# A change to a kernel

A Trainium2 kernel in raw Bass. Each change is traced through the code before it is run; then its result is given, and at the end why.

## The inputs

From the reference program:

~~~python
D_MODEL = 1024
BATCH = 1
SEQ = 2048
DEPTH = 1
CHUNK = 64
N_META = 16
HEAD_DIM = 64
A_HEADS = 8
A_KV_HEADS = 2
A_WINDOW = 128
A_WINDOW_CHUNKS = A_WINDOW // CHUNK
B_HEADS = 8
B_KV_RANK = 128
IDX_HEADS = 8
IDX_DIM = 64
TOPK_MAX = 256
B_Q_BLOCK = 64
D_FF = -(-8 * D_MODEL // (3 * 256)) * 256
DEEPNORM_ALPHA = (2 * DEPTH) ** 0.25
DEEPNORM_BETA = (8 * DEPTH) ** -0.25
A_Q = A_HEADS * HEAD_DIM
A_KV = A_KV_HEADS * HEAD_DIM
B_Q = B_HEADS * HEAD_DIM
IN_COLS = (A_Q, A_KV, A_KV, B_Q, B_KV_RANK, IDX_HEADS * IDX_DIM, IDX_DIM, IDX_HEADS, 2 * D_MODEL)
IN_WIDTH = sum(IN_COLS)
kernel_name = "hybrid_swa_sink_dsa_gated_deepnorm"
_drawn_inputs = setup_inputs
def setup_inputs(seed: int = 0) -> dict:
    key = jax.random.key(seed)
    ks = jax.random.split(key, 24)
    def nrm(k, shape, scale):
        return jax.random.normal(k, shape, jnp.float32) * scale
    beta = DEEPNORM_BETA
    return {
        "x": nrm(ks[0], (BATCH, SEQ, D_MODEL), 1.0),
        "meta_tokens": nrm(ks[1], (N_META, D_MODEL), 1.0),
        "ln0_g": 1.0 + nrm(ks[2], (D_MODEL,), 0.02),
        "ln0_b": nrm(ks[3], (D_MODEL,), 0.02),
        "w_in": nrm(ks[4], (DEPTH, D_MODEL, IN_WIDTH), D_MODEL ** -0.5),
        "b_gate": nrm(ks[5], (DEPTH, 2 * D_MODEL), 0.02),
        "kv_norm_g": 1.0 + nrm(ks[6], (DEPTH, B_KV_RANK), 0.02),
        "w_uk": nrm(ks[7], (DEPTH, B_HEADS, B_KV_RANK, HEAD_DIM), B_KV_RANK ** -0.5),
        "w_uv": nrm(ks[8], (DEPTH, B_HEADS, B_KV_RANK, HEAD_DIM), B_KV_RANK ** -0.5),
        "k_idx_g": 1.0 + nrm(ks[9], (DEPTH, IDX_DIM), 0.02),
        "k_idx_b": nrm(ks[10], (DEPTH, IDX_DIM), 0.02),
        "sinks": nrm(ks[11], (DEPTH, A_HEADS), 0.5),
        "w_o_a": nrm(ks[12], (DEPTH, A_Q, D_MODEL), A_Q ** -0.5 * beta),
        "w_o_b": nrm(ks[13], (DEPTH, B_Q, D_MODEL), B_Q ** -0.5 * beta),
        "w_out": nrm(ks[14], (DEPTH, D_MODEL, D_MODEL), D_MODEL ** -0.5 * beta),
        "ln1_g": 1.0 + nrm(ks[15], (DEPTH, D_MODEL), 0.02),
        "ln1_b": nrm(ks[16], (DEPTH, D_MODEL), 0.02),
        "w_ff_gate": nrm(ks[17], (DEPTH, D_MODEL, D_FF), D_MODEL ** -0.5),
        "w_ff_up": nrm(ks[18], (DEPTH, D_MODEL, D_FF), D_MODEL ** -0.5),
        "w_ff_down": nrm(ks[19], (DEPTH, D_FF, D_MODEL), D_FF ** -0.5 * beta),
        "ln2_g": 1.0 + nrm(ks[20], (DEPTH, D_MODEL), 0.02),
        "ln2_b": nrm(ks[21], (DEPTH, D_MODEL), 0.02),
    }
def setup_inputs(seed=0):
    import zlib
    import numpy as np
    out = dict(_drawn_inputs(seed))
    spreads = {}
    factors = {'meta_tokens': 8.0,
     'b_gate': 8.0,
     'kv_norm_g': 8.0,
     'k_idx_g': 5.134,
     'k_idx_b': 6.364,
     'sinks': 8.0,
     'ln1_g': 2.748,
     'ln1_b': 2.729,
     'ln2_g': 2.953,
     'ln2_b': 2.749}
    for name, (base, spread) in spreads.items():
        noise = np.random.default_rng([zlib.crc32(name.encode()), seed]).standard_normal(out[name].shape)
        drawn = base * np.exp(spread * noise) if base else spread * noise
        out[name] = __import__('jax').numpy.asarray(drawn.astype(out[name].dtype))
    for name, factor in factors.items():
        out[name] = (out[name] * factor).astype(out[name].dtype)
    return out
~~~

## The kernel

This version passes the check below. Parts that the changes do not touch are left out, as marked.

~~~python
from contextlib import ExitStack
import concourse.bass as bass
from concourse import mybir
ALU = mybir.AluOpType
ACT = mybir.ActivationFunctionType
AX = mybir.AxisListType.X
F32 = mybir.dt.float32
F32R = mybir.dt.float32r
I32 = mybir.dt.int32
BF16 = mybir.dt.bfloat16
P = 128
D = 1024
KT = D // P
SEQ = 2048
# ... lines 15 to 17 left out
HEADS = 8
DH = 64
# ... lines 20 to 22 left out
GROUP = 512
# ... lines 24 to 29 left out
START = 1
MARK = -3e38
R_QA, R_KA, R_VA, R_QB, R_CB, R_QI, R_KI, R_WI, R_GATE = 0, 512, 640, 768, 1280, 1408, 1920, 1984, 2048
SPLIT_CHUNKS = 16
GATE_COL = 1992
FIRST_CHUNKS, KEY_CHUNKS = [4, 5, 10, 15, 11, 12, 13, 14], 4
WIN = 2 * CHUNK + CHUNK
WA = META + WIN
TINY, TOP = 2.0 ** -126, 3e38
MANTISSA = 23
EXPONENTS = [64, 32, 16, 8, 4, 2, 1]
ROUNDS = len(EXPONENTS) + 1 + MANTISSA
TILES = SEQ // P
STEPS = TILES * HEADS
# ... lines 44 to 51 stand in the diff
class Scope(ExitStack):
    def __init__(self, nc, tag):
        super().__init__()
        self.nc, self.tag, self.all_sems = nc, tag, []
    def sb(self, name, shape, dt=F32):
        return self.enter_context(self.nc.sbuf_tensor(f"{self.tag}_{name}", shape, dt))
    def ps(self, name, shape):
        return self.enter_context(self.nc.psum_tensor(f"{self.tag}_{name}", shape, F32))
    def sem(self, name):
        self.all_sems.append(self.enter_context(self.nc.semaphore(f"{self.tag}_{name}")))
        return self.all_sems[-1]
    def begin(self, sp):
        for sem in self.all_sems:
            sp.sem_inc(sem, START)
    def sems(self, name, n=2):
        return [self.sem(f"{name}{i}") for i in range(n)]
def matmul3(pe, out, lhs_hi, lhs_lo, rhs_hi, rhs_lo, start, stop):
    pe.matmul(out, lhs_lo, rhs_hi, start=start, stop=False)
    pe.matmul(out, lhs_hi, rhs_hi, start=False, stop=False)
    return pe.matmul(out, lhs_hi, rhs_lo, start=False, stop=stop)
def make_identity(nc, pool, ident, ready):
    pool.memset(ident[:, :], 0.0)
    pool.drain()
    pool.affine_select(out=ident[:, :], in_=ident[:, :], compare_op=ALU.not_equal, fill=1.0, base=0,
                       pattern=[[-1, P]], channel_multiplier=1).then_inc(ready, 1)
def width(t):
    return META + P * (t + 1)
def blocks(t):
    many = -(-width(t) // 1024)
# ... lines 81 to 95 stand in the diff
        index = width(m // HEADS) + 200 if 0 <= m < STEPS else 0
        tally = 2 * width(2 * q + 2) + 600 if q >= 0 and 2 * q + 2 < TILES else 0
# ... lines 98 to 113 stand in the diff
FIRST_OF_LOAD = {k: min(u for u, x in enumerate(UNITS) if x[2] == k) for k in range(len(LOADS))}
LAST_OF_LOAD = {k: max(u for u, x in enumerate(UNITS) if x[2] == k) for k in range(len(LOADS))}
LAST_OF_GROUP = {g: max(u for u, x in enumerate(UNITS) if x[1] == g) for g in range(NG)}
UNIT_STEPS = unit_steps()
def units_in(n):
    return UNIT_STEPS.get(n, [])
def project_and_select(nc, x, meta_tokens, ln0_g, ln0_b, w_in, b_gate, kv_norm_g, k_idx_g, k_idx_b, h0, proj, v_nat, h_kept, c_kept, dist_kept):
    c_nat_kept, c_hi_kept, c_lo_kept = c_kept
    with Scope(nc, "pj") as s:
        h_hi, h_lo = [s.sb(f"h_hi{u}", [P, KT, GROUP], F32R) for u in range(2)], [s.sb(f"h_lo{u}", [P, KT, GROUP], F32R) for u in range(2)]
        ident = s.sb("ident", [P, P])
        half = s.sb("half", [P, 2])
        raw = [s.sb(f"raw{u}", [P, KT, P]) for u in range(2)]
        id_ready = s.sem("id_ready")
# ... lines 128 to 131 left out
        of_search = (s.sem("iota_ready"), s.sem("wi_loaded"), s.sem("wi_ready"), s.sem("widx_ready"), s.sem("qi_loaded"), s.sem("qi_hi"), s.sem("qi_lo"),
                     s.sem("idx_ready"), s.sem("rel_ready"), s.sem("rel_free"), s.sem("idx_done"), s.sems("count_ready"), s.sems("sign_ready"),
                     s.sems("cand_ready"), s.sems("kth_ready"), s.sem("fix_ready"), s.sem("fix_counted"), s.sem("dist_ready"), s.sem("dist_stored"))
# ... lines 135 to 137 left out
        with Scope(nc, "ln") as a:
# ... lines 139 to 176 left out
            with nc.Block() as block:
                @block.sync
                def _(sp):
# ... lines 180 to 207 left out
                    done = 0
                    for i in range(NT):
# ... lines 210 to 218 left out
                        if i >= 2:
                            for _ in sums_behind(i - 2):
                                store_sum(done)
                                done += 1
# ... lines 223 to 226 left out
                    for k in range(done, len(SUMS)):
# ... lines 228 to 234 left out
                def _(pool):
# ... lines 236 to 243 left out
                    def add_shift(i):
                        n = TOKENS[i][1]
                        pool.wait_ge(scaled, i + 1 + START)
                        pool.tensor_tensor(hb[i % 3][0:n, :], hb[i % 3][0:n, :], shift[0:n, :], ALU.add).then_inc(h_ready, 1)
# ... lines 248 to 258 left out
                def _(dve):
                    def statistics(i):
# ... lines 261 to 269 left out
                        dve.tensor_scalar(var_eps[u][0:n, :], mean_var[u][0:n, 1:2], 1e-5, None, ALU.add).then_inc(var_ready, 1)
# ... lines 271 to 288 left out
                def _(pe):
# ... lines 290 to 309 left out
                    done = 0
                    for i in range(NT):
                        turn(i)
                        for _ in sums_behind(i):
                            sums(done)
                            done += 1
                    for k in range(done, len(SUMS)):
                        sums(k)
                @block.scalar
                def _(act):
# ... lines 320 to 322 left out
                    def scale(i):
# ... lines 324 to 326 left out
                        act.activation(hb[i % 3][0:n, :], hb[i % 3][0:n, :], ACT.Copy, scale=rstd[u][0:n, :]).then_inc(scaled, 1)
# ... lines 328 to 342 left out
                    done = 0
                    for i in range(NT):
                        scale(i)
# ... lines 346 to 349 left out
                        if i >= 2:
                            for _ in sums_behind(i - 2):
                                copy_sum(done)
                                done += 1
                    high_part(NT - 1)
                    for k in range(done, len(SUMS)):
                        copy_sum(k)
            done_with = a.all_sems
        with Scope(nc, "se") as a:
            w_hi, w_lo = [a.sb(f"w_hi{u}", [P, KT, P], F32R) for u in range(2)], [a.sb(f"w_lo{u}", [P, KT, P], F32R) for u in range(2)]
            row = [a.sb(f"row{v}", [P, GROUP]) for v in range(3)]
            bias, bias_rows = a.sb("bias", [P, SPLIT_CHUNKS]), a.sb("bias_rows", [SPLIT_CHUNKS, P])
# ... lines 362 to 366 left out
            cn, kn, vn = [a.sb(f"cn{u}", [P, P]) for u in range(2)], [a.sb(f"kn{u}", [P, 2, DH]) for u in range(2)], a.sb("vn", [P, P])
            ch, cl = [a.sb(f"ch{u}", [P, P], F32R) for u in range(2)], [a.sb(f"cl{u}", [P, P], F32R) for u in range(2)]
            query_key = a.sb("query_key", [P, L])
            qi = a.sb("qi", [P, HEADS, P])
            qi_2 = [a.sb(f"qi_2{u}", [P, HEADS, P], F32R) for u in range(2)]
            w_idx = a.sb("w_idx", [P, TILES, HEADS])
            dist = a.sb("dist", [P, L])
            score = [a.sb("score0", [P, 2, L - 2 * P]), a.sb("score1", [P, 2, L])]
            ints = score[1][:, 0, :].bitcast(I32)
            rel = [a.sb(f"rel{u}", [P, WIDEST]) for u in range(RELS)]
            greater, equal = a.sb("greater", [P, L], BF16), a.sb("equal", [P, L], BF16)
            junk_v, junk_s = a.sb("junk_v", [P, L], BF16), a.sb("junk_s", [P, L], BF16)
            wi_all = dist[0:HEADS, 0:SEQ]
            undo = a.sb("undo", [P, 2])
# ... lines 381 to 386 stand in the diff
            acc = [a.ps(f"acc{u}", [P, GROUP]) for u in range(2)]
            nat, back = a.ps("nat", [P, 512]), a.ps("back", [P, 512])
            big_i = [a.ps(f"big_i{u}", [P, 1024]) for u in range(2)]
            (w_loaded, hi_ready, lo_ready, acc_ready, acc_copied, stored, h_loaded, g_loaded, key_loaded, nat_ready, square_ready, var_ready,
             rstd_ready, norm_ready, back_ready, key_hi, key_lo, v_stored, n_stored, c_stored) = of_units
            (iota_ready, wi_loaded, wi_ready, widx_ready, qi_loaded, qi_hi, qi_lo, idx_ready, rel_ready, rel_free, idx_done, count_ready,
             sign_ready, cand_ready, kth_ready, fix_ready, fix_counted, dist_ready, dist_stored) = of_search
            KEY_TILES = [(j, min(P, L - j)) for j in range(0, L, P)]
            NK = len(KEY_TILES)
            def cuts(t):
                many = 1 if width(t) < 400 else max(2, len(blocks(t)))
                size = -(-width(t) // many // META) * META
                return [(a, min(size, width(t) - a)) for a in range(0, width(t), size)]
            idx_at = {item: i for i, item in enumerate((m, b) for m in range(STEPS) for b in range(len(cuts(m // HEADS))))}
            def index_blocks(m):
                return len(cuts(m // HEADS)) if 0 <= m < STEPS else 0
# ... lines 403 to 413 left out
            def one(tile, c):
                return tile[:, c:c + 1]
# ... lines 416 to 421 left out
            with nc.Block() as block:
                @block.sync
                def _(sp):
# ... lines 425 to 450 left out
                    def store_row(u):
                        chunk, g, k = UNITS[u]
# ... lines 453 to 472 left out
                    for n in range(FIRST_STEP, LAST_STEP + 1):
                        m = n + IDX_AHEAD
                        for u in units_in(n):
                            chunk, g, k = UNITS[u]
# ... lines 477 to 493 left out
                    store_row(len(UNITS) - 1)
                    for v in range(3):
                        sp.wait_ge(stored[v], 16 * len(range(v, len(UNITS), 3)) + START)
# ... lines 497 to 502 left out
                def _(pool):
                    pool.iota(ints, pattern=[[-1, L]], base=META, channel_multiplier=1).then_inc(iota_ready, 1)
                    for e in range(MANTISSA):
                        pool.memset(one(powers, e), 2.0 ** -(e + 1))
# ... lines 507 to 515 left out
                    def low_parts(n, quarters):
                        for u in units_in(n):
                            k = UNITS[u][2]
                            if u == LAST_OF_LOAD[k] and k + 2 < len(LOADS):
                                low_part(k + 2, quarters)
# ... lines 521 to 523 left out
                        pool.tensor_tensor(rstd[0:rows, :], var_eps[0:rows, :], half[0:rows, :], ALU.pow).then_inc(rstd_ready, 1)
                    def low_index(t):
                        pool.drain()
                        pool.wait_ge(qi_hi, t + 1 + START)
                        pool.tensor_tensor(qi_2[t % 2][DH:P, :, :], qi[DH:P, :, :], f32(qi_2[t % 2][DH:P, :, :]), ALU.subtract).then_inc(qi_lo, 1)
                        pool.drain()
                    def orient(q, c):
                        w = width(2 * q + c)
                        pool.wait_ge(count_ready[c], (ROUNDS + 1) * (q - 1) + 1 + START)
                        pool.tensor_scalar(one(sign, c), one(count, c), float(2 * TOPK - w if c else TOPK), 2.0, ALU.is_ge, ALU.mult)
                        pool.memset(one(cand, c), -1.0 if c else 1.0)
                        pool.drain()
                        pool.tensor_scalar(one(sign, c), one(sign, c), -1.0, None, ALU.add)
                        pool.drain()
# ... lines 538 to 546 stand in the diff
                            pool.tensor_scalar(one(step, c), one(count, c), one(wanted, c), up - down, ALU.is_ge, ALU.mult)
                            pool.drain()
                            pool.tensor_scalar(one(cand, c), one(step, c), down, one(cand, c), ALU.add, ALU.mult).then_inc(cand_ready[c], 1)
                        elif r == len(EXPONENTS):
                            pool.tensor_scalar(one(step, c), one(count, c), one(wanted, c), 0.5, ALU.is_ge, ALU.mult)
                            pool.drain()
                            pool.tensor_scalar(one(cand, c), one(step, c), 0.5, one(cand, c), ALU.add, ALU.mult)
                            pool.drain()
                            pool.tensor_scalar(one(cand, c), one(cand, c), -TINY if c else TINY, one(cand, c), ALU.is_le if c else ALU.is_ge, ALU.mult)
                            pool.drain()
                            pool.tensor_scalar(steps[:, c, :], powers[:, :], one(cand, c), None, ALU.mult)
# ... lines 558 to 563 stand in the diff
                            pool.drain()
                            if i < MANTISSA - 1:
                                pool.tensor_tensor(one(cand, c), one(base, c), one(step, c), ALU.add).then_inc(cand_ready[c], 1)
                                pool.drain()
                                after = min(i + 2, MANTISSA - 1)
                                pool.tensor_tensor(one(base, c), one(cand, c), steps[:, c, after:after + 1], ALU.subtract)
                            else:
                                pool.tensor_tensor(one(kth, c), one(base, c), one(step, c), ALU.add)
                        pool.drain()
                    def settle_a(q):
                        pool.tensor_scalar(one(undo, 0), one(sign, 0), 1.0, None, ALU.mult)
                        pool.tensor_tensor(one(kth, 0), one(kth, 0), one(sign, 0), ALU.mult)
                        pool.drain()
                        pool.sem_inc(kth_ready[0], 1)
                    def settle_first(q):
                        pool.tensor_scalar(one(undo, 1), one(sign, 1), 1.0, None, ALU.mult)
                        pool.tensor_scalar(one(kth, 1), one(kth, 1), -1.0, None, ALU.mult)
                        pool.drain()
                        pool.tensor_tensor(fix_cand[:, :], one(kth, 1), steps[:, 1, MANTISSA - 1:MANTISSA], ALU.subtract).then_inc(fix_ready, 1)
                        w = width(2 * q + 1)
                        pool.tensor_scalar(one(wanted, 1), one(wanted, 1), 0.5, (w + 1) * 0.5, ALU.mult, ALU.add)
                        pool.drain()
                    def settle_second(q):
                        pool.wait_ge(fix_counted, q + START)
                        pool.tensor_scalar(one(step, 1), fix_count[:, :], one(wanted, 1), steps[:, 1, MANTISSA - 1:MANTISSA], ALU.is_ge, ALU.mult)
                        pool.drain()
                        pool.tensor_tensor(one(kth, 1), one(kth, 1), one(step, 1), ALU.subtract)
                        pool.drain()
                        pool.tensor_tensor(one(kth, 1), one(kth, 1), one(sign, 1), ALU.mult).then_inc(kth_ready[1], 1)
                        pool.drain()
                    def part_a(n, half):
# ... lines 595 to 597 left out
                        elif q:
                            judge(q, 0, r)
                            if r == ROUNDS - 1:
                                settle_a(q)
                    def part_b(n, half):
                        q, r = search_b(n, half)
                        if n >= 0 and n % (2 * HEADS) == 0 and half == 0 and n:
                            settle_second(n // (2 * HEADS))
                        if q and r < 0:
                            orient(q, 1)
                        elif q:
                            judge(q, 1, r)
                            if r == ROUNDS - 1:
                                settle_first(q)
                    low_part(0)
                    low_part(1)
                    low_index(0)
                    for n in range(FIRST_STEP, LAST_STEP + 1):
                        m = n + IDX_AHEAD
                        for u in units_in(n - 1):
# ... lines 618 to 630 stand in the diff
                def _(pe):
                    def turn_keys(j):
                        n = KEY_TILES[j][1]
                        pe.wait_ge(key_loaded, 48 * (j + 1) + START)
                        pe.wait_ge(norm_ready, j + START)
                        pe.wait_ge(square_ready, j + START)
                        pe.transpose(nat[0:n, 0:P], cin[:, 0:n], ident[:, :])
                        pe.transpose(nat[0:n, 2 * P:2 * P + DH], kin[:, 0:n], ident[0:DH, 0:DH])
                        pe.transpose(nat[0:n, P:2 * P], vin[:, 0:n], ident[:, :]).then_inc(nat_ready, 1)
                    def turn_back(j):
                        n = KEY_TILES[j][1]
                        pe.wait_ge(norm_ready, j + 1 + START)
                        pe.wait_ge(key_lo, j + START)
                        pe.transpose(back[:, 0:n], cn[j % 2][0:n, :], ident[0:n, 0:n])
                        pe.transpose(back[:, P:P + n], kn[j % 2][0:n, :, :].rearrange("p a d -> p (a d)"), ident[0:n, 0:n]).then_inc(back_ready, 1)
                    def unit(u):
                        chunk, g, k = UNITS[u]
# ... lines 648 to 676 left out
                    for n in range(FIRST_STEP, LAST_STEP + 1):
                        m = n + IDX_AHEAD + 2
                        for b in range(index_blocks(m)):
                            index(m, b)
                        for u in units_in(n):
# ... lines 682 to 687 left out
                def _(act):
# ... lines 689 to 695 left out
                    def evacuate(u):
                        chunk, g, k = UNITS[u]
                        act.wait_ge(acc_ready, u + 1 + START)
                        if u >= 3:
                            act.wait_ge(stored[u % 3], 16 * (u // 3) + START)
                        if chunk < SPLIT_CHUNKS:
                            act.activation(row[u % 3][:, :], acc[u % 2][:, :], ACT.Copy).then_inc(acc_copied, 1)
                        else:
                            at = chunk - SPLIT_CHUNKS
                            act.activation(row[u % 3][:, :], acc[u % 2][:, :], ACT.Sigmoid, bias=bias[:, at:at + 1]).then_inc(acc_copied, 1)
# ... lines 706 to 724 left out
                    def rectify(m, b):
                        i = idx_at[m, b]
                        wb = cuts(m // HEADS)[b][1]
                        act.wait_ge(idx_ready, i + 1 + START)
                        if i >= RELS:
                            act.wait_ge(rel_free, i - RELS + 1 + START)
                        act.activation(rel[i % RELS][:, 0:wb], big_i[i % 2][:, 0:wb], ACT.Relu).then_inc(rel_ready, 1)
                    def orient(q):
                        t = 2 * q + 1
                        act.wait_ge(idx_done, t + 1 + START)
                        act.wait_ge(fix_ready, q - 1 + START)
                        act.activation(junk_s[:, 0:width(t)], score_of(t), ACT.Sign, accum_out=one(count, 1)).then_inc(count_ready[1], 1)
                    def flip(q):
                        t = 2 * q + 1
                        act.wait_ge(sign_ready[1], q + START)
# ... lines 740 to 747 stand in the diff
                        if q and r < 0:
                            orient(q)
                        elif q:
                            if r == 0:
                                flip(q)
                            tally(q, r)
                    high_part(0)
                    high_part(1)
                    act.wait_ge(wi_ready, 1 + START)
                    act.activation(w_idx[:, :, :], back[:, 0:TILES * HEADS].rearrange("p (t h) -> p t h", h=HEADS), ACT.Copy,
                                   scale=HEADS ** -0.5 * DH ** -0.5)
                    act.activation(bias[:, :], back[:, P:P + SPLIT_CHUNKS], ACT.Copy)
                    act.drain()
                    act.sem_inc(widx_ready, 1)
                    high_index(0)
                    for n in range(FIRST_STEP, LAST_STEP + 1):
                        m = n + IDX_AHEAD
# ... lines 765 to 787 stand in the diff
                        n = KEY_TILES[j][1]
                        dve.wait_ge(square_ready, j + 1 + START)
                        dve.bn_stats(stats[0:n, :], nat[0:n, 2 * P:2 * P + DH])
                        dve.drain()
                        dve.bn_aggr(mean_var[0:n, :], stats[0:n, :])
                        dve.drain()
                        dve.tensor_scalar(var_eps[0:n, 1:2], mean_var[0:n, 1:2], 1e-5, None, ALU.add)
                        dve.tensor_scalar(var_eps[0:n, 0:1], square[0:n, :], 1.0 / P, 1e-6, ALU.mult, ALU.add)
                        dve.drain()
                        dve.sem_inc(var_ready, 1)
                        dve.wait_ge(rstd_ready, j + 1 + START)
                        if j >= 2:
                            dve.wait_ge(n_stored[j % 2], 16 * (j // 2) + START)
                        if j >= 2:
# ... lines 802 to 807 left out
                        dve.tensor_tensor(kn[j % 2][0:n, 0, :], kn[j % 2][0:n, 1, :], kb[0:n, :], ALU.add)
# ... lines 809 to 815 left out
                    def sum_index(m, b):
# ... lines 817 to 823 left out
                        else:
                            dve.scalar_tensor_tensor(out=out, in0=rel[i % RELS][:, 0:wb], scalar=w_idx[:, t, h:h + 1], in1=out,
                                                     op0=ALU.mult, op1=ALU.add).then_inc(rel_free, 1)
# ... lines 827 to 831 left out
                    def orient(q):
                        dve.wait_ge(kth_ready[0], q - 1 + START)
                        dve.tensor_scalar(junk_v[:, 0:width(2 * q)], score_of(2 * q), 0.0, None, ALU.is_ge, ALU.add, accum_out=one(count, 0)).then_inc(count_ready[0], 1)
                    def flip(q):
                        dve.wait_ge(sign_ready[0], q + START)
                        dve.tensor_scalar(score_of(2 * q), score_of(2 * q), one(sign, 0), None, ALU.mult)
                        dve.drain()
                    def tally(q, r):
                        t = 2 * q
                        dve.wait_ge(cand_ready[0], ROUNDS * (q - 1) + r + 1 + START)
                        dve.tensor_scalar(junk_v[:, 0:width(t)], score_of(t), one(cand, 0), None, ALU.is_ge, ALU.add,
                                          accum_out=one(count, 0)).then_inc(count_ready[0], 1)
                    def tally_fix(q):
                        t = 2 * q + 1
                        dve.wait_ge(fix_ready, q + START)
                        dve.tensor_scalar(greater[:, 0:width(t)], score_of(t), fix_cand[:, :], None, ALU.is_ge, ALU.add,
                                          accum_out=fix_count[:, :]).then_inc(fix_counted, 1)
                    def restore(t):
                        c, x = t % 2, score_of(t)
                        dve.wait_ge(kth_ready[c], t // 2 + START)
                        dve.tensor_scalar(x, x, one(undo, c), None, ALU.mult)
                        dve.drain()
                    def mark_above(t):
                        c, w, x = t % 2, width(t), score_of(t)
                        dve.tensor_scalar(greater[:, 0:w], x, one(kth, c), None, ALU.is_gt, ALU.add, accum_out=one(above, c))
                        dve.drain()
                    def mark_equal(t):
                        c, w, x = t % 2, width(t), score_of(t)
                        dve.tensor_scalar(equal[:, 0:w], x, one(kth, c), None, ALU.is_equal)
                        dve.tensor_scalar(one(left, c), one(above, c), -1.0, float(TOPK), ALU.mult, ALU.add)
                        dve.drain()
                    def number_equal(t):
                        c, w, x = t % 2, width(t), score_of(t)
                        dve.tensor_tensor_scan(x, equal[:, 0:w], equal[:, 0:w], 0.0, ALU.add, ALU.max)
                        dve.drain()
                    def choose(t):
                        c, w, x = t % 2, width(t), score_of(t)
                        dve.scalar_tensor_tensor(out=equal[:, 0:w], in0=x, scalar=one(left, c), in1=equal[:, 0:w], op0=ALU.is_le, op1=ALU.mult)
                        dve.drain()
                    def join(t):
                        w = width(t)
                        dve.tensor_tensor(equal[:, 0:w], equal[:, 0:w], greater[:, 0:w], ALU.add)
# ... lines 874 to 880 left out
                    def first_pair():
# ... lines 882 to 889 left out
                        dve.tensor_scalar(one(kth, 1), eights[:, 2, 0:1], -1.0, None, ALU.mult)
# ... lines 891 to 917 left out
                    def distances(t):
# ... lines 919 to 922 left out
                        dve.scalar_tensor_tensor(out=dist[:, 0:w], in0=query_key[:, 0:w], scalar=float(P * t), in1=hidden[:, 0:w], op0=ALU.add, op1=ALU.max)
# ... lines 924 to 928 left out
                    def part_a(n, half):
                        q, r = search_a(n, half)
                        if q and r < 0:
                            orient(q)
                        elif q:
                            if r == 0:
                                flip(q)
                            tally(q, r)
                    dve.wait_ge(iota_ready, 1 + START)
                    dve.tensor_copy(query_key[:, :], ints)
                    dve.drain()
                    dve.wait_ge(widx_ready, 1 + START)
                    dve.wait_ge(g_loaded, 48 + START)
                    for n in range(FIRST_STEP, LAST_STEP + 1):
                        m = n + IDX_AHEAD
# ... lines 944 to 950 stand in the diff
                            if u < NK:
                                normalize(u)
                        t, at = selected(n)
                        if t:
                            select(t, at, 0)
                        for b in range(index_blocks(m))[:1]:
                            sum_index(m, b)
                        part_a(n, 1)
                        for b in range(index_blocks(m))[1:]:
                            sum_index(m, b)
                        if index_blocks(m) and m % HEADS == HEADS - 1:
                            hide(m // HEADS)
                        if t:
# ... lines 964 to 968 left out
def attention(nc, proj, v_nat, w_uk, w_uv, sinks, attn, c_kept, dist_kept):
    c_nat_kept, c_hi_kept, c_lo_kept = c_kept
    with Scope(nc, "at") as s:
# ... lines 972 to 1027 left out
        def log_blocks(n):
            return len(blocks(n // HEADS)) if n < STEPS else 0
        turn_order, log_order = [], [("log", n, b) for n in range(2) for b in range(log_blocks(n))] + [("log", 2, 0)]
        for n in range(STEPS):
            t, h = divmod(n, HEADS)
            turn_order += transposed_in(n)[0] + transposed_in(n)[1]
            if h == 1:
                log_order.append(("window", t, 0))
            log_order += [("log", n + 2, b) for b in range(1, log_blocks(n + 2))[:1]]
            if h == 1:
                log_order.append(("window", t, 1))
            log_order += [("log", n + 2, b) for b in range(2, log_blocks(n + 2))]
            if n + 3 < STEPS:
                log_order.append(("log", n + 3, 0))
        turn_order += [("out", TILES - 1, 0), ("out", TILES - 1, 1)]
        turn_at = {item: divmod(i, 2)[::-1] for i, item in enumerate(turn_order)}
        pt_at = {item: divmod(i, PT)[::-1] for i, item in enumerate(x for x in turn_order if x[0] != "out")}
        log_at = {item: i for i, item in enumerate(log_order)}
        misc_order = [("absorbed", 0, 0), ("absorbed", 0, 1)]
        for t in range(TILES):
            misc_order += [("product_b", t - 1)] * (t > 0) + [("absorbed", t + 1, 0), ("absorbed", t + 1, 1)] * (t + 1 < TILES)
            misc_order.append(("product_a", t))
        misc_order.append(("product_b", TILES - 1))
        misc_at = {item: i for i, item in enumerate(misc_order)}
        def of_parity(tile, n):
            return tile[:, :, :].rearrange("p (j e) q -> p j e q", e=2)[:, :, n, :]
        with nc.Block() as block:
# ... lines 1055 to 1118 left out
            def _(pool):
# ... lines 1120 to 1143 left out
                def divisor_a(t):
                    pool.wait_ge(exp_a, 4 * (t + 1) + START)
                    pool.tensor_tensor(rden_a[:, :], den_a[:, :], sink_e[:, :], ALU.add).then_inc(sink_used, 1)
# ... lines 1147 to 1154 left out
                for n in range(STEPS):
# ... lines 1156 to 1170 left out
            def _(pe):
# ... lines 1172 to 1208 left out
                def transpose(item):
# ... lines 1210 to 1213 left out
                    elif f == 0:
# ... lines 1215 to 1220 left out
                    else:
                        for m, (a, rows) in enumerate(fours(n // HEADS)[f]):
                            last = pe.transpose(turn[u][0:rows, m * P:m * P + P], u_b[n % 3][:, a:a + rows], ident[:, :])
                    last.then_inc(turn_ready[u], 1)
                def weigh(item):
# ... lines 1226 to 1240 left out
                    else:
                        w = width(n // HEADS)
                        for m, (a, rows) in enumerate(fours(n // HEADS)[f]):
# ... lines 1244 to 1267 left out
                for n in range(STEPS):
# ... lines 1269 to 1304 left out
                    if n + 3 < STEPS:
                        logits(n + 3, 0)
                for item in transposed_in(STEPS - 1)[1]:
# ... lines 1308 to 1312 left out
            def _(act):
# ... lines 1314 to 1320 left out
                def latent_exp(n):
# ... lines 1322 to 1324 left out
                    act.activation(u_b[n % 3][:, 0:width(t)], u_b[n % 3][:, 0:width(t)], ACT.Exp, bias=min_b[:, c, len(blocks(t)) - 1:len(blocks(t))],
                                   scale=-1.0, accum_out=den_b[:, c:c + 1]).then_inc(p_ready, 1)
                def window_exp(t, n):
# ... lines 1328 to 1330 left out
                    for h in (2 * n, 2 * n + 1):
                        last = act.activation(u_a[:, h, :], u_a[:, h, :], ACT.Exp, bias=bias_a[:, h:h + 1], scale=2.0 ** -(h + 1),
                                              accum_out=den_a[:, h:h + 1])
                    last.then_inc(exp_a, 1)
                def evacuate(item):
                    u, k = turn_at[item]
                    v, kv = pt_at[item]
                    kind, n, f = item
                    four = fours(n // HEADS)[f] if kind == "latent" else [(0, WH)] * 4
                    rows, many = four[0][1], len(four)
                    act.wait_ge(turn_ready[u], k + 1 + START)
                    act.wait_ge(pt_free[v], kv + START)
                    act.activation(p_t[v][0:rows, 0:many, :], turn[u][0:rows, 0:many * P].rearrange("p (m q) -> p m q", m=many),
                                   ACT.Copy).then_inc(turn_free[u], 1)
# ... lines 1345 to 1364 left out
                for n in range(STEPS):
                    t, h = divmod(n, HEADS)
                    turned = transposed_in(n)
                    for item in turned[0][:2]:
                        store(item[2], item[1]) if item[0] == "out" else evacuate(item)
                    for item in turned[0][2:]:
                        store(item[2], item[1]) if item[0] == "out" else evacuate(item)
# ... lines 1372 to 1377 left out
                    if n + 1 < STEPS:
                        latent_exp(n + 1)
                    for item in turned[1][:2]:
                        evacuate(item)
                    for item in turned[1][2:]:
                        evacuate(item)
# ... lines 1384 to 1388 left out
                evacuate_context(STEPS - 1)
# ... lines 1390 to 1393 left out
            def _(dve):
# ... lines 1395 to 1411 left out
                def latent(n, b):
# ... lines 1413 to 1424 left out
                    dve.tensor_tensor_reduce(u_b[n % 3][:, a0:a0 + wb], big_l[i % 2][:, 0:wb], dist[t % 2][:, a0:a0 + wb], 2.0 ** -(h + 1),
                                             min_b[:, c, b - 1:b] if b else TOP, ALU.add, ALU.min, min_b[:, c, b:b + 1]).then_inc(log_free, 1)
# ... lines 1427 to 1433 left out
                def window(t, n):
                    if n == 0:
# ... lines 1436 to 1438 left out
                        dve.tensor_scalar(dist_a[:, 0:META], ints[:, 0:META], float(P * t), None, ALU.add)
# ... lines 1440 to 1463 left out
                for n in range(STEPS):
                    t, h = divmod(n, HEADS)
                    if n + 2 < STEPS:
# ... lines 1467 to 1479 left out
def mix_and_ffn(nc, proj, attn, h0, h1_turned_d, h1_nat, w_o_a, w_o_b, w_out, ln1_g, ln1_b, w_gate, w_up, w_down, ln2_g, ln2_b, out):
    with Scope(nc, "ff") as s:
# ... lines 1482 to 1494 left out
        part_a, part_b = s.sb("part_a", [P, GROUP]), s.sb("part_b", [P, GROUP])
        mixed = [s.sb(f"mixed{u}", [P, GROUP]) for u in range(2)]
        silu, feature = [part_a, part_b], mixed[0]
# ... lines 1498 to 1525 left out
        order = []
        for g in range(NG):
            for n in range(KT):
                order.append((n % 2, ("mix", g, n)))
                if g and 1 <= n <= TPG:
                    order.append((2 + (n - 1) % 2, ("turn", g - 1, n - 1)))
            order += [(a, ("sum", g, a)) for a in range(TPG)]
        order += [(a, ("turn", NG - 1, a)) for a in range(TPG)]
        pair_at = {}
        for a in range(TPG):
            for i, item in enumerate(x for p, x in order if p == a):
                pair_at[item] = (a, i)
        FREED1 = [sum(p == a for p, _ in order) for a in range(TPG)]
        def piece(tile, k):
            return tile[:, bass.ds(k, 1), :].rearrange("p a c -> p (a c)")
        with nc.Block() as block:
            @block.sync
            def _(sp):
# ... lines 1544 to 1566 left out
                for n, v in enumerate((ln1_g, ln1_b)):
# ... lines 1568 to 1620 left out
            def _(act):
# ... lines 1622 to 1625 left out
                def high_block(g, b):
                    if b < 2 * KT:
                        high_part(b % 2, use1(g, b), loaded1(g, b))
                    elif g + 1 < NG:
# ... lines 1630 to 1721 left out
                for j in range(NG):
                    for i in range(3):
# ... lines 1724 to 1726 left out
                        elif i == 2:
                            act.wait_ge(h1_ready, TPG * NG + START)
                            for n, v in enumerate((ln2_g, ln2_b)):
# ... lines 1730 to 1763 left out
            def _(dve):
# ... lines 1765 to 1767 left out
                def mix(g, n):
# ... lines 1769 to 1773 left out
                    dve.tensor_tensor(part_b[:, :], bank[:, 2 * pair + 1, :], gates[u][:, 1, :], ALU.mult)
# ... lines 1775 to 1779 left out
                    dve.tensor_tensor(mixed[u][:, :], part_a[:, :], part_b[:, :], ALU.add).then_inc(mix_ready, 1)
                    dve.drain()
                def add(tile, a):
                    for b in range(2):
                        last = dve.scalar_tensor_tensor(out=tile[:, a, b * 512:b * 512 + 512], in0=tile[:, a, b * 512:b * 512 + 512],
                                                        scalar=ALPHA, in1=bank[:, 2 * a + b, :], op0=ALU.mult, op1=ALU.add)
                    last.then_inc(pair_free[a], 1)
                    dve.drain()
                def add1(g):
                    dve.wait_ge(h0_loaded, 16 * (g + 1) + START)
                    for a in range(TPG):
                        dve.wait_ge(sums_ready, TPG * g + a + 1 + START)
                        add(resid[g % 2], a)
                def normalize(stage, tile, a, done):
# ... lines 1794 to 1798 left out
                    dve.tensor_scalar(var_eps[:, a:a + 1], mean_var[:, a, 1:2], 1e-5, None, ALU.add).then_inc(var_ready, 1)
# ... lines 1800 to 1803 left out
                    dve.scalar_tensor_tensor(out=tile[:, a, :], in0=tile[:, a, :], scalar=rstd[:, a:a + 1], in1=ln[1][:, :],
                                             op0=ALU.mult, op1=ALU.add).then_inc(done, 1)
# ... lines 1806 to 1835 left out
                for a in range(TPG):
                    dve.wait_ge(sums_ready, TPG * last + a + 1 + START)
                    add(resid[last % 2], a)
# ... lines 1839 to 1849 left out
                def add2(j):
                    if j:
                        dve.wait_ge(resid_loaded, 16 * j + START)
                    for a in range(TPG):
                        dve.wait_ge(sums_ready, TPG * (NG + j) + a + 1 + START)
                        add(resid[(j + 1) % 2], a)
# ... lines 1856 to 1876 left out
            def _(pe):
# ... lines 1878 to 1880 left out
                def turned(dst, u, first, count, hi, lo, hi_first, waits=None):
                    for c in range(count):
# ... lines 1883 to 1885 left out
                        last = matmul3(pe, dst, w_hi[u][:, w], w_lo[u][:, w], hi[:, hi_first + c, :], lo[:, hi_first + c, :],
                                       c == 0, c == count - 1)
# ... lines 1888 to 1894 left out
                def natural(u, first, last_one, hi, lo, at, order=range(TPG), free=None):
                    for a in order:
# ... lines 1897 to 1953 left out
def build(nc, x, meta_tokens, ln0_g, ln0_b, w_in, b_gate, kv_norm_g, w_uk, w_uv, k_idx_g, k_idx_b, sinks, w_o_a, w_o_b,
# ... lines 1955 to 1960 left out
    c_kept = (nc.dram_tensor("c_nat_kept", (L, P), F32, kind="Internal").ap(), nc.dram_tensor("c_hi_kept", (P, L), F32, kind="Internal").ap(),
              nc.dram_tensor("c_lo_kept", (P, L), F32, kind="Internal").ap())
# ... lines 1963 to 1973 left out
def kernel(**inputs):
# ... lines 1975 to 1979 left out
    for name in _INS:
        a = np.ascontiguousarray(inputs[name])
        arrays[f"in_{name}"] = a
        args.append(nc.dram_tensor(f"in_{name}", a.shape, mybir.dt.from_np(a.dtype), kind="ExternalInput").ap())
    args.append(nc.dram_tensor("out_0", (1, SEQ, D), F32, kind="ExternalOutput").ap())
# ... lines 1985 to 1987 left out
~~~

## The check

Each version is built for the chip and then run in the instruction-level simulator with its race detector on. The run must end, and the outputs must be finite and agree with the reference within bounds. A version can fail by a data race, a semaphore race, a deadlock, NaN or inf, wrong values, a read of memory that it has not written, or a refusal by the build. The simulator fills memory that was never written with NaN and refuses most reads of bytes that still belong to an earlier tile.

## Change 1, to the kernel above

~~~diff
--- before.py
+++ after.py
@@ -44,8 +44,8 @@
 WH = WA // 2
 PT = 4
 IDX_AHEAD = 4 * HEADS
-FIRST_STEP, LAST_STEP = -IDX_AHEAD - 5, STEPS - HEADS - 1
-SINGLES = 5
+FIRST_STEP, LAST_STEP = -IDX_AHEAD - 6, STEPS - HEADS - 1
+RELOAD_STEPS = 3
 WIDEST, RELS = 976, 3
 def f32(ap):
     return ap.bitcast(F32)
@@ -81,15 +81,8 @@
     size = -(-width(t) // many // META) * META
     return [(a, min(size, width(t) - a)) for a in range(0, width(t), size)]
 def unit_order():
-    paired, single = OTHERS[:-SINGLES], OTHERS[-SINGLES:]
-    order = [(c, g) for c in paired for g in (2, 3)] + [(c, 2) for c in single] + [(c, 3) for c in single]
-    order += [(c, 0) for c in OTHERS[:SINGLES]] + [(c, 1) for c in OTHERS[:SINGLES]] + [(c, g) for c in OTHERS[SINGLES:] for g in (0, 1)]
-    loads, units = [], []
-    for i, (c, g) in enumerate(order):
-        if i == 0 or order[i - 1][0] != c:
-            loads.append(c)
-        units.append((c, g, len(loads) - 1))
-    return units, loads
+    units = [(c, g, k) for k, c in enumerate(OTHERS) for g in (2, 3)]
+    return units + [(c, g, len(OTHERS) + k) for k, c in enumerate(OTHERS) for g in (0, 1)], 2 * OTHERS
 def unit_steps():
     def columns(n):
         m, (t, h), (q, at) = n + IDX_AHEAD, divmod(n, HEADS), divmod(n + HEADS, 2 * HEADS)
@@ -98,16 +91,19 @@
         chosen = [1, 2, 1, 2, 1, 1, 1, 0][h] * width(t + 1) if 0 < t < TILES - 1 else 0
         return 200 + 1.2 * index + tally + chosen
     steps, lead, passed, total = {}, -FIRST_STEP - IDX_AHEAD, 0, sum(columns(n) for n in range(-IDX_AHEAD, LAST_STEP + 1))
-    done = 0
+    done = half_done = 0
     for n in range(FIRST_STEP, LAST_STEP + 1):
         passed += columns(n) if n >= -IDX_AHEAD else 0
-        due = n - FIRST_STEP + 1 if n < -IDX_AHEAD else lead + (len(UNITS) - lead) * passed / total + 0.01
-        m = n + IDX_AHEAD + 3
+        due = n - FIRST_STEP + 1 if n < -IDX_AHEAD else lead + (len(UNITS) - lead) * passed / total + 0.01 + (n >= LAST_STEP - 8)
+        m = n + IDX_AHEAD + 4
         if m >= 0 and m % HEADS == 0 and m < STEPS:
             due = max(due, m // HEADS + 3)
-        many = min(int(due), len(UNITS)) - done
+        many = min(int(due) - done, 1, len(UNITS) - done)
+        if done == len(UNITS) // 2 and n <= half_done + RELOAD_STEPS:
+            many = 0
         steps[n] = list(range(done, done + many))
         done += many
+        half_done = n if many and done == len(UNITS) // 2 else half_done
     return steps
 OTHERS = [0, 1, 2, 3, 6, 7, 8, 9] + list(range(SPLIT_CHUNKS, 2 * SPLIT_CHUNKS))
 UNITS, LOADS = unit_order()
@@ -381,6 +377,7 @@
             count, wanted, sign = a.sb("count", [P, 2]), a.sb("wanted", [P, 2]), a.sb("sign", [P, 2])
             step, base, cand = a.sb("step", [P, 2]), a.sb("base", [P, 2]), a.sb("cand", [P, 2])
             kth, fix_count, fix_cand = a.sb("kth", [P, 2]), a.sb("fix_count", [P, 1]), a.sb("fix_cand", [P, 1])
+            limit, verdict = a.sb("limit", [P, 1]), a.sb("verdict", [P, 1])
             above, left = a.sb("above", [P, 2]), a.sb("left", [P, 2])
             powers, steps = a.sb("powers", [P, MANTISSA]), a.sb("steps", [P, 2, MANTISSA])
             eights = a.sb("eights", [P, 3, 8])
@@ -538,9 +535,14 @@
                         span = 2 * TOPK - 1 - w
                         pool.tensor_scalar(one(wanted, c), one(sign, c), float(span if c else span * 0.5), 0.0 if c else (w + 1) * 0.5, ALU.mult, ALU.add)
                         pool.drain()
+                        if c:
+                            pool.tensor_scalar(limit[:, :], one(wanted, c), -1.0, 0.5, ALU.mult, ALU.add)
+                            pool.drain()
                         pool.sem_inc(sign_ready[c], 1)
                         pool.sem_inc(cand_ready[c], 1)
                     def judge(q, c, r):
+                        if c and len(EXPONENTS) < r < ROUNDS - 1:
+                            return
                         pool.wait_ge(count_ready[c], (ROUNDS + 1) * (q - 1) + 2 + r + START)
                         if r < len(EXPONENTS):
                             up, down = 2.0 ** EXPONENTS[r], 2.0 ** -EXPONENTS[r]
@@ -558,6 +560,12 @@
                             pool.drain()
                             pool.tensor_tensor(one(base, c), one(cand, c), steps[:, c, 1:2], ALU.add)
                             pool.tensor_tensor(one(cand, c), one(cand, c), steps[:, c, 0:1], ALU.add).then_inc(cand_ready[c], 1)
+                        elif c:
+                            pool.tensor_scalar(one(step, c), one(count, c), one(wanted, c), -1.0, ALU.is_ge, ALU.add)
+                            pool.drain()
+                            pool.tensor_tensor(one(step, c), one(step, c), steps[:, c, MANTISSA - 1:MANTISSA], ALU.mult)
+                            pool.drain()
+                            pool.tensor_tensor(one(kth, c), one(cand, c), one(step, c), ALU.add)
                         else:
                             i = r - len(EXPONENTS) - 1
                             pool.tensor_scalar(one(step, c), one(count, c), one(wanted, c), steps[:, c, i:i + 1], ALU.is_ge, ALU.mult)
@@ -618,13 +626,13 @@
                             if u < NK:
                                 inverse_root(u)
                         part_a(n, 0)
-                        low_parts(n - 2, [0])
+                        low_parts(n - 3, [0])
                         part_b(n, 0)
-                        low_parts(n - 2, [1])
+                        low_parts(n - 3, [1])
                         part_a(n, 1)
-                        low_parts(n - 2, [2])
+                        low_parts(n - 3, [2])
                         part_b(n, 1)
-                        low_parts(n - 2, [3])
+                        low_parts(n - 3, [3])
                         if m >= 0 and m % HEADS == 4 and m // HEADS + 1 < TILES:
                             low_index(m // HEADS + 1)
                 @block.tensor
@@ -740,8 +748,15 @@
                         act.activation(score_of(t), score_of(t), ACT.Identity, scale=one(sign, 1))
                         act.drain()
                     def tally(q, r):
-                        t = 2 * q + 1
-                        act.wait_ge(cand_ready[1], ROUNDS * (q - 1) + r + 1 + START)
+                        t, i = 2 * q + 1, r - len(EXPONENTS) - 1
+                        if i <= 0:
+                            act.wait_ge(cand_ready[1], (len(EXPONENTS) + 2) * (q - 1) + r + 1 + START)
+                        else:
+                            act.drain()
+                            act.activation(verdict[:, :], one(count, 1), ACT.Sign, bias=limit[:, :])
+                            act.drain()
+                            act.activation(one(cand, 1), verdict[:, :], ACT.Identity, scale=steps[:, 1, i:i + 1], bias=one(cand, 1))
+                            act.drain()
                         act.activation(junk_s[:, 0:width(t)], score_of(t), ACT.Sign, bias=one(cand, 1), accum_out=one(count, 1)).then_inc(count_ready[1], 1)
                     def part_b(n, half):
                         q, r = search_b(n, half)
@@ -765,23 +780,24 @@
                         part_b(n, 0)
                         for b in range(index_blocks(m + 1))[:1]:
                             rectify(m + 1, b)
-                        part_b(n, 1)
-                        for b in range(index_blocks(m + 1))[1:]:
-                            rectify(m + 1, b)
-                        for u in units_in(n - 1):
+                        for u in units_in(n - 2):
                             k = UNITS[u][2]
                             evacuate(u)
                             if 0 < u <= NK:
                                 high_keys(u - 1)
                             if u == LAST_OF_LOAD[k] and k + 2 < len(LOADS):
                                 high_part(k + 2)
+                        part_b(n, 1)
+                        for b in range(index_blocks(m + 1))[1:]:
+                            rectify(m + 1, b)
                         for u in units_in(n):
                             if u < NK:
                                 squares(u)
                         if m >= 0 and m % HEADS == 3 and m // HEADS + 1 < TILES:
                             high_index(m // HEADS + 1)
-                    for u in units_in(LAST_STEP):
-                        evacuate(u)
+                    for n in (LAST_STEP - 1, LAST_STEP):
+                        for u in units_in(n):
+                            evacuate(u)
                 @block.vector
                 def _(dve):
                     def normalize(j):
@@ -944,7 +960,7 @@
                         if measured(n) is not None and n > 0:
                             distances(measured(n))
                         part_a(n, 0)
-                        for u in units_in(n - 2):
+                        for u in units_in(n - 3):
                             if 0 < u <= NK:
                                 low_keys(u - 1)
                         for u in units_in(n - 1):
~~~

### Trace

1. The hunks in diff order.
   - FIRST_STEP becomes -38, and SINGLES is replaced by RELOAD_STEPS = 3.
   - `unit_order` gives 48 units with g in (2, 3), then 48 with g in (0, 1); LOADS is `2 * OTHERS`, 48 loads.
   - `unit_steps` caps at one unit per step, pauses at the half, looks ahead by 4, and adds 1 near the end.
   - `limit` and `verdict`, each [P,1], are new in SBUF.
   - Pool `orient` writes `limit`; `judge` skips c=1 rounds 8..29 and gets a new last-round branch.
   - Pool `low_parts` moves from n-2 to n-3.
   - ACT `tally` computes `cand` itself for i > 0, and its `cand_ready[1]` count changes.
   - ACT evacuation and `high_keys` move to units_in(n-2), before `part_b(n, 1)`, with a longer tail.
   - DVE `low_keys` moves to n-3.

2. Counts of `cand_ready[1]`. Per q, Pool increments once in `orient`, seven times in r=0..6 and once in r=7, so 9. ACT waits `(7+2)*(q-1)+r+1` for r=0..8: 1..9 for q=1, 10..18 for q=2. These match. `count_ready[1]` still gets 1+31 = 32 per q. Pool's last judge waits `32*(q-1)+2+30` = 32q, and the next `orient` waits 32q+1. Both match.

3. Search arithmetic. After r=7, cand = L+s0. Is `cand += sign*s_i` the old recurrence? Since s_{i-1}=2s_i, a pass gives L+s_{i-1}+s_i and a miss gives L+s_i, as `base` did. At r=30, i=22, and Pool adds (is_ge - 1)*s22, giving L+s22 or L, the old `kth`. Steps share cand's negative sign for c=1, so direction holds. All sums are multiples of 2^(e-23) below 2^(e+1), exact in fp32.

4. Can `verdict` be 0? Its argument is count - wanted + 0.5. Count is a sum of signs; wanted is ±span, an integer. The argument is a half-integer, never 0. `settle_first` rewrites `wanted` only after the last judge, and `limit` is separate.

5. Ordering of the new accesses. `limit` reads `wanted` after a drain, and another drain precedes `pool.sem_inc(sign_ready[c], 1)`; ACT has waited on both semaphores before r=9. `steps[:,1,:]` is followed by a drain before the `cand_ready` increment that r=8 waits on. ACT drains after the accumulator, after `verdict` and after `cand`, which covers each same-engine read. Pool neither reads count nor writes cand[1] during r=8..29. At r=30 Pool reads ACT's cand after count_ready 32q, raised by the tally behind ACT's drain. The next ACT `orient` overwrites count only after `fix_ready`, behind that judge. Pool's next write of `limit` follows a wait on ACT's next `orient`. Pool's `base` read of cand comes before the incrementing cand write; ACT's first write comes later still.

6. Operands: [P,1] scale and bias on ACT in SBUF are legal, and Identity and Sign were already used with them. Pool's scalar forms repeat existing shapes. SBUF grows by a few bytes per partition; the total cannot be formed.

7. Do all 96 units get a step? Summing `columns` in blocks of eight steps gives 4902, 6131, 7360, 19789, 21018, 29943, 32324, 38801, 41182, 47659, 50040, 56517, 58898, 65375, 67756, 74233, 53648, 19024, 20176, total 714776, or 7942 per unit for 90 units. Due is 43.7 after n=55, so unit 47 falls near n=60; then three empty steps. Near n=63 done is 48 and due 50.8. At one per step done is 56, 64, 72, 80, 88 against due 58.2, 66.4, 75.0, 84.3, 91.1. At n=111 done reaches the due value; with +1, 96 is reached before 119. No unit is lost.

8. Can `many` go negative? The bump t+3 at n=8t-36 is 3 at -36 (natural due 3), 4 at -28 (6.3), 5 at -20 (about 7.1). Due never falls, so done never falls.

9. Accumulator banks. With one unit per step, PE step N reuses acc after evacuate(u-2), at the latest in ACT iteration N. ACT N needs index output of PE N-1 only. No cycle. In the tail, any units of steps 118 and 119 would be evacuated by the new two-step loop.

10. Weights. Load k's last unit at step s gives `high_part(k+2)` in ACT s+2 and `low_part` in Pool s+3. PE needs load k+2 at s+3 or later, and Pool s+3 waits only on DVE and ACT iterations not beyond s+3, which need PE index output of s+2 or earlier. It closes.

11. Index needs keys. For tile t, PE iteration 8t-34 needs `low_keys(t+1)`, tied to unit t+2, due by step 8t-36. That lands in DVE 8t-33, before its `normalize` and `sum_index`, and `high_keys` lands in ACT 8t-34 before `squares`. Neither needs PE 8t-34. The look-ahead of 4 pays for the extra lag.

12. Key pipeline while units are consecutive. `turn_back(j)` waits `key_lo` j, that is `low_keys(j-1)`. If unit j is at step s, that runs in DVE s+3 after `high_keys(j-1)` in ACT s+2. `turn_back(j)` presumably sits in PE s+1. ACT s+1 has `squares(j+1)` and DVE s+2 has `normalize(j+1)`, both earlier in their streams and both needing `turn_keys(j+1)`, PE s+1. So PE must issue `turn_keys(j+1)` before `turn_back(j)`. The old lags did not require that. The PE calls are in lines left out, as are sync's key loads and stores. If `turn_keys` comes first, its waits on norm_ready j+1 and square_ready j+1 are met from DVE s+1 and ACT s, and, sync's key loads apart, everything proceeds. The printed lines do not decide it.

13. The h reload at the half is also left out. Group 2 now ends at unit 46 and group 3 at 47, and the pause gives three steps; waits on `h_loaded` would make lateness a delay, but the lines are unseen.

14. Weighing. The search rewrite, unit count and tails close on printed lines. The riskiest new access is ACT's write of `one(cand, 1)`, closed by the `act.drain()` behind it and the final wait on `count_ready`. The remaining danger is a deadlock through the key lag of step 12, which is possible but not shown. The forecast is a pass, with a hang as the main alternative.

Verdict before the run: it passes the check (chance of passing: 66 in 100).

### Result

The version passed the check.

## Why change 1 passed

A near version failed with a data race:

~~~text
RaceCondition: Single-core race (core 0)
READ(se_count) without proper synchronization with prior op WRITE(se_count) which is Activation instruction #218, but this READ is only synchronized with Activation instructions through #216.
Prior Instruction I-9249 : ACT Activation wait:S[pj_cand_ready1]>=10 out=[dt.bfloat16@se_junk_s_set:[[2064, 128], [1, 528]], dt.float32@se_count_set+1:[[2, 128], [1, 1]]] in=[dt.float32@se_score1_set+2064:[[4128, 128], [1, 528]], dt.float32@se_cand_set+1:[[2, 128], [1, 1]], 1, 0] func=ActivationFunctionType.Sign  update:S[pj_count_ready1]++1
[cut]
~~~

From that version to this one:

~~~diff
--- before.py
+++ after.py
@@ -753,4 +753,5 @@
                             act.wait_ge(cand_ready[1], (len(EXPONENTS) + 2) * (q - 1) + r + 1 + START)
                         else:
+                            act.drain()
                             act.activation(verdict[:, :], one(count, 1), ACT.Sign, bias=limit[:, :])
                             act.drain()
~~~

The place most easily broken is the bisection that moved onto ACT. `judge` now returns for c = 1 in rounds 8 to 29, so Pool's `cand_ready[1]` handshake no longer separates two tallies. In `tally`, the Sign activation accumulates into `one(count, 1)`, and the next round's `verdict` activation reads it on the same engine. The `act.drain()` that opens the `else:` branch orders that pair.

The near version differs only by that line. Its message names the writer: wait `S[pj_cand_ready1]>=10`, width 528, accumulator output `se_count_set+1`. With START = 1 this is q = 1, r = 8 (9 · 0 + 8 + 1 + 1 = 10), on tile t = 3. The reader is likely the round-9 `verdict` activation; its line is cut.

The rule comes from the message, and the Trainium skill's vector-engine page agrees: a ScalarE accumulator output used as the next op's `scale` was measured stale without a semaphore. In the kernel before the change, Pool read `count` after a `count_ready[1]` wait and ACT resumed on `cand_ready[1]`.

The other links hold too. Drains follow `verdict` and `cand`, the argument is a half-integer so Sign is never 0, and Pool's last read waits for 32q.

On a chip. No chip run of this version is shown, and a pass in the simulator leaves that open.

The trace in hindsight. The forecast was right. Step 5 decided it: "ACT drains after the accumulator" is the line the near version lacks.

Step 7 has slips. "total 714776" is 714758; the entries from "29943" (29942) to "74233" (74230) run 1 to 3 high. "At n=111 done reaches the due value": it first does at n = 107, with 92. In step 8, "(6.3)" is 6.4. None changes a conclusion.

Step 12 rested on a guess about PE order ("presumably"), and step 13 on unseen sync lines. The pass settles that neither hangs in the simulator.

To carry over. When a handshake through another engine is replaced by a chain on one engine, check that every accumulator output and [P,1] result has a drain or semaphore before the next instruction on that engine reads it as an input, scale or bias.
